# A change to a kernel

A Trainium2 kernel in raw Bass. Each change is traced through the code before it is run; then its result is given, and at the end why.

## The inputs

From the reference program:

~~~python
D_MODEL = 1024
BATCH = 1
SEQ = 512
DEPTH = 1
N_META = 16
BLOCK_Q = 128
EPS = 1e-6
NEG_INF = -1e30
SSM_WIDTH = D_MODEL // 2
SSM_GROUP = 16
SSM_GROUPS = SSM_WIDTH // SSM_GROUP
SSM_STATE = 64
DT_MIN = 1e-3
DT_MAX = 1e-1
ATT_HEADS = 4
QK_DIM = 64
V_DIM = 2 * QK_DIM
ATT_WIDTH = ATT_HEADS * V_DIM
QK_COLS = ATT_HEADS * 2 * QK_DIM
IN_COLS = SSM_WIDTH + 2 * QK_COLS + ATT_WIDTH + 2 * D_MODEL
SPLITS = (SSM_WIDTH,
          SSM_WIDTH + QK_COLS,
          SSM_WIDTH + 2 * QK_COLS,
          SSM_WIDTH + 2 * QK_COLS + ATT_WIDTH,
          SSM_WIDTH + 2 * QK_COLS + ATT_WIDTH + D_MODEL)
D_FF = ((8 * D_MODEL // 3 + 127) // 128) * 128
CONV_W = 3
DEPTH_2 = 2
GLA_HEADS = 4
GLA_DK = D_MODEL // 2 // GLA_HEADS
GLA_DV = D_MODEL // GLA_HEADS
GLA_GATE_RANK = 16
GLA_TAU = 16.0
GLA_CHUNK = 64
NSA_HEADS = 16
NSA_GROUPS = 4
NSA_HPG = NSA_HEADS // NSA_GROUPS
NSA_HEAD_DIM = D_MODEL // NSA_HEADS
CMP_BLOCK = 32
CMP_STRIDE = 16
CMP_HIDDEN = 256
SLC_BLOCK = 64
def setup_inputs(seed=0):
    out = dict(first_inputs(seed))
    for name, value in second_inputs(seed + 1).items():
        if name != "x":
            out[name + "_2"] = value
    return out
def setup_inputs(seed=0):
    import zlib
    import numpy as np
    out = dict(_drawn_inputs(seed))
    spreads = {}
    factors = {'ssm_a_re': 200.0,
     'ssm_glu_b': 8.0,
     'conv_b': 3.193,
     'gla_norm_g_2': 3.464,
     'nsa_cmp_pe_2': 3.792,
     'ssm_a_im': 10.739,
     'ssm_log_dt': 2.73,
     'ssm_b_re': 11.721,
     'ssm_b_im': 19.061,
     'ssm_c_re': 11.363,
     'ssm_c_im': 14.065}
    for name, (base, spread) in spreads.items():
        noise = np.random.default_rng([zlib.crc32(name.encode()), seed]).standard_normal(out[name].shape)
        drawn = base * np.exp(spread * noise) if base else spread * noise
        out[name] = __import__('jax').numpy.asarray(drawn.astype(out[name].dtype))
    for name, factor in factors.items():
        out[name] = (out[name] * factor).astype(out[name].dtype)
    return out
~~~

## The kernel

This version passes the check below. Parts that the changes do not touch are left out, as marked.

~~~python
from contextlib import ExitStack, contextmanager
import math
import numpy as np
import concourse.bass as bass
from concourse import mybir
F32 = mybir.dt.float32
I32 = mybir.dt.int32
U32 = mybir.dt.uint32
ALU = mybir.AluOpType
ACT = mybir.ActivationFunctionType
AX = mybir.AxisListType
P = 128
D = 1024
KD = D // P
SEQ = 512
META = 16
T1 = SEQ + META
HALF = T1 // 2
TT = SEQ // P
EPS = 1e-6
LN_EPS = 1e-5
# ... lines 22 to 29 left out
GH = 4
NH = 16
NG = 4
NCMP = 31
# ... lines 34 to 39 stand in the diff
    eye = np.eye(P, dtype=np.float32)
    c["ident"] = eye
    half = np.zeros((P, P), np.float32)
    half[:64, :64] = half[64:, 64:] = 1 / 64
    c["mean64"] = half
# ... lines 45 to 71 left out
    s["cos"], s["sin"] = rope(np.arange(SEQ))
    s["coscmp"], s["sincmp"] = rope(end)
    swap = np.zeros((P, P), np.float32)
    for b in (0, 64):
        for k in range(8):
# ... lines 77 to 86 stand in the diff
        for n in names:
            w = d[n].shape[1]
            out[n] = (at, at + w)
            at += w
# ... lines 91 to 98 left out
        ins.then_inc(self.sem, 1)
        self.eng.wait_ge(self.sem, self.n)
class Weights:
    def __init__(self, ring, landed, used):
# ... lines 103 to 108 stand in the diff
        self.total[n % RING] += 16 * len(parts)
        self.target.append(self.total[n % RING])
        return n
    def slot(self, n):
        return self.ring[:, n % RING, :]
    def retire(self, n, ins):
        ins.then_inc(self.used, 1)
        self.n_used += 1
        self.free[n] = (self.used, self.n_used)
    def retired_by(self, n, sem, value):
        self.free[n] = (sem, value)
# ... lines 120 to 129 stand in the diff
def slab_view(k, w):
    return lambda s: s[:, 0:k * w].rearrange("p (k w) -> p k w", k=k)
def tile_of(v, r=P):
    return v[0:r]
TILES1 = [(P, t, META + P * t) for t in range(TT)] + [(META, TT, 0)]
TILES2 = [(P, t, P * t) for t in range(TT)]
HALVES = ((0, HALF), (HALF, T1))
class Program:
    def __init__(self, nc, A, places1, places2, root):
        self.nc, self.A, self.p1, self.p2, self.root, self.stage_sems = nc, A, places1, places2, root, []
        self.ps = root.enter_context(nc.psum_tensor("ps", [P, 8, 512], F32))
# ... lines 141 to 150 stand in the diff
            yield ctx
    def recycle_semaphores(self):
        self.nc.clear_and_free_semaphores(self.stage_sems)
        self.stage_sems = []
        self.nc.all_engine_barrier()
    def sem(self, name):
        s = self.nc.alloc_semaphore(name=name)
        self.stage_sems.append(s)
        return s
    def sems(self, tag, *names):
        return [self.sem(f"{tag}_{x}") for x in names]
    def sb(self, ctx, name, shape, dt=F32):
        return ctx.enter_context(self.nc.sbuf_tensor(name, shape, dt))
    def const(self, which, name):
        a, b = (self.p1 if which == 1 else self.p2)[name]
        return self.A[f"const{which}"][:, a:b]
    def fm_slabs(self, w, c0, n, width=256):
        k = w.shape[0] // P
        return [self.W.add((slab_view(k, width), w[:, c0 + i * width:c0 + (i + 1) * width]
                            .rearrange("(k p) w -> p k w", p=P))) for i in range(n)]
    def tm_slabs(self, w, c0=0):
        return [self.W.add((slab_view(2, D), w[i * 256:(i + 1) * 256, c0:c0 + D]
                            .rearrange("(k p) w -> p k w", p=P))) for i in range(w.shape[0] // 256)]
    def cmp_slabs(self, w):
        return [self.W.add(*[(lambda s, h=h: s[64 * h:64 * h + 64, :].rearrange("p (k w) -> p k w", k=8),
# ... lines 176 to 191 stand in the diff
        self.n_glu = self.fm_slabs(A["ssm_glu_w"][0], 0, 1, 512)
        self.n_so, self.n_ao = [], []
        for i in range(2):
            self.n_so += self.fm_slabs(A["w_ssm_out"][0], i * 512, 1, 512)
            self.n_ao += self.fm_slabs(A["w_att_out"][0], i * 512, 1, 512)
# ... lines 197 to 208 left out
        self.n_moe = [self.moe_slabs(0)]
# ... lines 210 to 217 left out
    def fm_product(self, slab, kt, w, col, rhs, spans, done, m=P):
        v = slab_view(kt, w)(self.W.slot(slab))
        for bank, a, b in spans:
            for k in range(kt):
                ins = self.nc.tensor.matmul(self.ps[0:m, bank, 0:b - a], v[:, k, col:col + m], rhs(k, a, b),
                                            start=(k == 0), stop=(k == kt - 1))
        ins.then_inc(done, 1)
        return ins
    def tm_product(self, pe, slabs, lhsT, done, before=0, bank_free=None):
        n = 2 * len(slabs)
        for i, s in enumerate(slabs):
            self.W.arrived(pe, s)
            v = slab_view(2, D)(self.W.slot(s))
            for kk in range(2):
                k = 2 * i + kk
                for t in range(TT):
# ... lines 234 to 239 left out
                    if k == n - 1:
                        ins.then_inc(done, 1)
# ... lines 242 to 245 left out
    def norm_stage(self, tag, tiles, src, dst, dstT, kind, gam, bet, eps, loads=(), to_dram=None):
        nc, ps, W = self.nc, self.ps, self.W
        with self.new_stage() as ctx:
# ... lines 249 to 253 left out
            loaded, epsset, centred, rs, normed, turned, evac, dve_own, act_own = self.sems(
# ... lines 255 to 257 left out
            def _(act):
# ... lines 259 to 274 left out
                for i, (r, t, c0) in enumerate(tiles):
                    for hf in range(2):
                        act.wait_ge(turned, 2 * i + hf + 1)
                        v = ps[:, (2 * i + hf) % 8, :].rearrange("p (k c) -> p k c", k=4)[:, :, 0:r]
                        nc.scalar.copy(dstT[:, 4 * hf:4 * hf + 4, c0:c0 + r], v).then_inc(evac, 1)
# ... lines 280 to 324 left out
            def _(sp):
                W.send(sp)
                if to_dram is not None:
                    for i, (r, t, c0) in enumerate(tiles):
                        sp.wait_ge(normed, i + 1)
                        sp.dma_start(to_dram[t * P:(t + 1) * P, :], dst[:, t, :]).then_inc(self.out_stored, 16)
                    sp.wait_ge(self.out_stored, 16 * n)
    def s5_prepare(self, m, first_loads):
        nc, ps, W, A = self.nc, self.ps, self.W, self.A
        with self.new_stage() as ctx:
            ident = self.ident
# ... lines 336 to 343 left out
            loaded, par, padded, turned, sin_in, sin_out, own = self.sems(
# ... lines 345 to 362 left out
            def _(act):
                for to, frm in loads:
                    act.dma_start(to, frm).then_inc(loaded, 16)
                act.wait_ge(sin_in, 1)
                nc.scalar.activation(v["sn"], v["r"], ACT.Sin).then_inc(sin_out, 1)
                nc.scalar.activation(v["sh"], v["r"], ACT.Sin, scale=0.5).then_inc(sin_out, 1)
                for i in range(4):
                    act.wait_ge(turned, i + 1)
                    nc.scalar.copy(m["s5m"][:, i, :, :], ps[:, i, :].rearrange("p (t c) -> p t c", t=4))
            @block.vector
            def _(dve):
# ... lines 374 to 379 left out
                def reduce_by(x, parts):
                    src = x
                    for c in parts:
                        link(V.scalar_tensor_tensor(v["r"], v["kf"], -c, src, ALU.mult, ALU.add))
                        src = v["r"]
# ... lines 385 to 444 left out
            def _(pe):
                pe.wait_ge(loaded, 16 * (len(loads) + len(first_loads)))
                pe.wait_ge(padded, 1)
                for i in range(4):
                    for t in range(4):
                        src = bpad[:, i, 4 * t:4 * t + 4].rearrange("p j g c -> p (j g c)") if i < 2 else \
                            cpad[:, i - 2, t].rearrange("p g c -> p (g c)")
                        ins = nc.tensor.transpose(ps[:, i, t * P:(t + 1) * P], src, ident[:])
                    ins.then_inc(turned, 1)
            @block.sync
            def _(sp):
                for to, frm in first_loads:
                    sp.dma_start(to, frm).then_inc(loaded, 16)
                sp.wait_ge(loaded, 16 * (len(loads) + len(first_loads)))
                W.send(sp)
    def project_and_s5(self, m):
        nc, ps, W = self.nc, self.ps, self.W
# ... lines 462 to 565 left out
            def _(sp):
                W.send(sp)
    def qk_norm_stage(self, m):
        nc, ps, W, A = self.nc, self.ps, self.W, self.A
# ... lines 570 to 656 left out
            def _(sp):
                W.send(sp)
    def diff_attention(self, m):
        nc, ps, W = self.nc, self.ps, self.W
        units = [(hd, i) for hd in range(H1) for i in range(TT + 1)]
# ... lines 662 to 772 left out
            def _(sp):
                W.send(sp)
    def mix_stage(self, m):
        nc, ps, W, A = self.nc, self.ps, self.W, self.A
# ... lines 777 to 906 left out
            def _(sp):
                W.send(sp)
    def ffn_stage(self, hT, gT):
        nc, ps, W, A, h = self.nc, self.ps, self.W, self.A, self.h
# ... lines 911 to 985 left out
            def _(sp):
                W.send(sp)
    def first_block(self, stop=None):
        A, sb = self.A, self.sb
        with ExitStack() as ctx:
            m = {"hT": sb(ctx, "hT", [P, KD, T1]), "s5m": sb(ctx, "s5m", [P, 4, 4, P]),
                 "pw": sb(ctx, "pw", [P, 3, PAIRS, SC]), "dcol": sb(ctx, "dcol", [P, 4])}
            with ExitStack() as mid:
                m["qkvT"] = sb(mid, "qkvT", [P, 16, T1])
                m["gateT"] = sb(mid, "gateT", [P, 16, T1])
# ... lines 996 to 1021 left out
    def gla_project(self, m):
        nc, ps, W, A = self.nc, self.ps, self.W, self.A
        with self.new_stage() as ctx:
            sb = self.sb
            xT, qd, kn, kt = m["xT"], m["qd"], m["kn"], m["kt"]
# ... lines 1027 to 1031 left out
            X, mn, e = (sb(ctx, n, [P, GH, SEQ]) for n in ("gl_x", "gl_mn", "gl_e"))
# ... lines 1033 to 1093 left out
            def _(dve):
# ... lines 1095 to 1103 left out
                for hd in range(GH):
# ... lines 1105 to 1110 left out
                    V.tensor_tensor(mn[:, hd].rearrange("p (n t) -> p n t", t=64), c3,
                                    c3[:, :, 63:64].broadcast_to([P, 8, 64]), ALU.subtract).then_inc(dd_done, 1)
                dve.wait_ge(qk_out, 8)
                for hd in range(GH):
                    dve.wait_ge(eb_done, 2 * hd + 2)
                    V.tensor_copy(m["dec"][:, hd, :], e[:, hd].rearrange("p (n t) -> p n t", t=64)[:, :, 63]).then_inc(own, 1)
                    V.scalar_tensor_tensor(qd[:, hd], qd[:, hd], float(P) ** -0.5, e[:, hd], ALU.mult, ALU.mult).then_inc(own, 1)
# ... lines 1118 to 1123 left out
            def _(sp):
                W.send(sp)
    def gla_chunks(self, m):
        nc, ps, W = self.nc, self.ps, self.W
        with self.new_stage() as ctx:
# ... lines 1129 to 1134 left out
            loaded, zeroed, kt_done, kt_out, s_done, s_out, kv_done, st_done, o_done, o_out = self.sems(
                "gc", "loaded", "zeroed", "kt_done", "kt_out", "s_done", "s_out", "kv_done", "st_done", "o_done", "o_out")
            units = [(n, hd) for n in range(8) for hd in range(GH)]
            N = len(units)
            block = ctx.enter_context(nc.Block())
            def rows(n):
                return slice(64 * (n % 2), 64 * (n % 2) + 64)
            @block.tensor
            def _(pe):
# ... lines 1144 to 1148 left out
                for it in range(N + 2):
                    if it < N:
                        n, hd = units[it]
                        c = slice(64 * n, 64 * n + 64)
                        if it >= 2:
                            pe.wait_ge(s_out, it - 1)
# ... lines 1155 to 1162 left out
                    if u >= 0:
                        n, hd = units[u]
                        pe.wait_ge(s_out, u + 1)
# ... lines 1166 to 1176 left out
            def _(act):
                act.dma_start(mask[:], self.const(2, "glamask")).then_inc(loaded, 16)
                for t in range(TT):
                    act.wait_ge(kt_done, t + 1)
                    nc.scalar.copy(ktok[:, t, :], ps[:, t, :]).then_inc(kt_out, 1)
                for t in range(TT):
                    for hd in range(GH):
                        act.wait_ge(o_done, GH * (2 * t + 1) + hd + 1)
                        nc.scalar.copy(o[:, t, 256 * hd:256 * hd + 256], ps[:, 2 + hd, 0:256])\
                            .then_inc(o_out, 1)
            @block.vector
            def _(dve):
                V = nc.vector
                V.memset(S[:], 0.0).then_inc(zeroed, 1)
                dve.wait_ge(zeroed, 1)
                dve.wait_ge(loaded, 16)
                for it in range(N):
# ... lines 1194 to 1197 left out
                    V.copy_predicated(S[rows(n), it % 4, :], mask[rows(n), :].bitcast(U32), ps[rows(n), it % 2, 0:64])\
                        .then_inc(s_out, 1)
# ... lines 1200 to 1210 left out
            def _(sp):
                W.send(sp)
    def gla_out(self, m):
        nc, ps, W, A, h = self.nc, self.ps, self.W, self.A, self.h
        with self.new_stage() as ctx:
# ... lines 1216 to 1221 left out
            loaded, start, rs, o_ready, turned, t_out, y_done, y_out, own, actown = self.sems(
# ... lines 1223 to 1225 left out
            def _(pe):
                for t in range(TT):
                    pe.wait_ge(o_ready, t + 1)
                    for k in range(KD):
                        ins = nc.tensor.transpose(ps[:, 2 * t + k // 4, (k % 4) * P:(k % 4) * P + P], o[:, t, k * P:(k + 1) * P],
                                                  self.ident[:])
                    ins.then_inc(turned, 1)
                pe.wait_ge(t_out, TT)
                self.tm_product(pe, self.n_go, lambda k, t: oT[:, k, P * t:P * (t + 1)], y_done)
            @block.scalar
            def _(act):
                act.dma_start(gn[:], A["gla_norm_g_2"][0].partition_broadcast(P)).then_inc(loaded, 16)
# ... lines 1238 to 1245 left out
                for t in range(TT):
                    act.wait_ge(turned, t + 1)
                    nc.scalar.copy(oT[:, :, P * t:P * (t + 1)],
                                   ps[:, 2 * t:2 * t + 2, :].rearrange("p b (k c) -> p (b k) c", k=4)).then_inc(t_out, 1)
            @block.vector
            def _(dve):
                link = Chain(dve, own)
                V = nc.vector
                V.memset(eps[:], LN_EPS).then_inc(start, 1)
# ... lines 1255 to 1261 left out
                for t in range(TT):
                    dve.wait_ge(y_done, t + 1)
                    x = h[:, t, :].rearrange("p (a c) -> p a c", a=2)
                    V.scalar_tensor_tensor(x, x, ALPHA, ps[:, 2 * t:2 * t + 2, :], ALU.mult, ALU.add).then_inc(y_out, 1)
# ... lines 1266 to 1272 stand in the diff
            wr = sb(ctx, tag + "_wr", [P, KD, NE])
# ... lines 1274 to 1291 stand in the diff
                pe.wait_ge(loaded, 16 * len(loads))
                for t in range(TT):
                    for k in range(KD):
# ... lines 1295 to 1343 stand in the diff
                V = nc.vector
                def rank(dst, x, n, below):
                    link(V.memset(beats[:, :, 0:n, :], 0.0))
                    for c in range(4):
                        for a, b, op in ((0, c, ALU.is_gt), (c + 1, 4, ALU.is_ge)):
                            if a < b:
                                link(V.tensor_tensor(beats[:, c, 0:n, a:b], x[:, :, c:c + 1].broadcast_to([P, n, b - a]),
                                                     x[:, :, a:b], op))
                    for c in range(1, 4):
# ... lines 1353 to 1359 stand in the diff
                rank(by4(sel), by4(biased), 16, 2.0)
# ... lines 1361 to 1404 stand in the diff
                m = {"xT": xT, "qd": sb(gl, "qd", [P, GH, SEQ]), "kn": sb(gl, "kn", [P, GH, SEQ]),
                     "kt": sb(gl, "kt", [P, GH, SEQ]), "v": sb(gl, "gv", [P, TT, D]), "r": sb(gl, "gr", [P, TT, D]),
                     "dec": sb(gl, "dec", [P, GH, 8])}
                self.gla_project(m)
                m["o"] = sb(gl, "go", [P, TT, D])
                self.gla_chunks(m)
# ... lines 1411 to 1421 stand in the diff
            self.norm_stage("l1", TILES2, h, h, xT, "ln", g, b, LN_EPS, loads=ln_loads(0, 1))
            self.nsa(xT)
            if stop == "nsa":
# ... lines 1425 to 1431 stand in the diff
        with ExitStack() as ctx:
            m = {"xT": xT, "qT": sb(ctx, "nqT", [P, KD, SEQ]), "kd": sb(ctx, "nkd", [P, 2, NG, SEQ]),
                 "vsw": sb(ctx, "nvsw", [P, TT, 512]), "gates": sb(ctx, "ngates", [P, TT, 48]),
# ... lines 1435 to 1441 left out
    def nsa_project(self, m):
        nc, ps, W, A = self.nc, self.ps, self.W, self.A
        with self.new_stage() as ctx:
            sb = self.sb
            xT, kd = m["xT"], m["kd"]
            raw = sb(ctx, "np_raw", [P, 2, SEQ])
            t2 = sb(ctx, "np_t2", [P, 2, SEQ])
# ... lines 1449 to 1452 left out
            loaded, pr_done, raw_out, sw_done, rope_done, kc_out, v_done, v_out, g_done, g_out, dup, own, cosd = self.sems(
# ... lines 1454 to 1466 left out
            def _(pe):
# ... lines 1468 to 1510 left out
                ins.then_inc(g_done, 1)
                W.retired_by(self.n_gate, g_done, 1)
            @block.scalar
            def _(act):
                for to, frm in loads:
                    act.dma_start(to, frm).then_inc(loaded, 16)
                for it, (kind, n, i, what) in enumerate(tiles):
                    if kind == "rope":
# ... lines 1519 to 1523 left out
                        nc.scalar.copy(raw[:, r % 2], ps[:, it % 4, :]).then_inc(raw_out, 1)
                for t in range(TT):
                    act.wait_ge(v_done, t + 1)
                    nc.scalar.copy(m["vsw"][:, t, :], ps[:, (6 + t) % 8, :]).then_inc(v_out, 1)
                act.wait_ge(g_done, 1)
# ... lines 1529 to 1531 left out
            def _(dve):
# ... lines 1533 to 1536 left out
                for it, (kind, n, i, what) in enumerate(tiles):
                    if kind == "flat":
                        dve.wait_ge(pr_done, it + 1)
                        src = ps[:, it % 4, :].rearrange("p (n t) -> p n t", t=16)
# ... lines 1541 to 1554 left out
                    V.scalar_tensor_tensor(t2[:, 0], raw[:, s], scale, cos[:], ALU.mult, ALU.mult).then_inc(cosd, 1)
# ... lines 1556 to 1558 left out
                    if what[0] == "q":
                        V.tensor_tensor(m["qT"][:, what[1], :], t2[:, 0], t2[:, 1], ALU.add).then_inc(rope_done, 1)
# ... lines 1561 to 1573 left out
            def _(sp):
                W.send(sp)
                for j in range(2):
                    for i in range(2):
                        sp.wait_ge(rope_done, 8 + 2 * j + i + 1)
                        for g in range(2):
                            a, b = slice(64 * g, 64 * g + 64), slice(64 - 64 * g, 128 - 64 * g)
                            sp.dma_start(kd[b, j, 2 * i + g, :], kd[a, j, 2 * i + g, :]).then_inc(dup, 16)
                sp.wait_ge(dup, 16 * 8)
    def nsa_compress(self, m):
        nc, ps, W, A = self.nc, self.ps, self.W, self.A
        with self.new_stage() as ctx:
# ... lines 1586 to 1591 left out
            t1 = sb(ctx, "cm_t1", [P, 2 * C2])
            cs = sb(ctx, "cm_cs", [P, 2 * NCMP])
            swap = sb(ctx, "cm_swap", [P, P])
            loaded, h_done, h_out, k_done, k_out, sw_done, v_done, v_out, own = self.sems(
# ... lines 1596 to 1604 left out
            def _(pe):
                for kv in range(2):
                    for q in range(4):
# ... lines 1608 to 1610 left out
                        for p8 in range(8):
                            pos = 8 * q + p8
                            half, p16 = divmod(pos, 16)
# ... lines 1614 to 1640 left out
            def _(act):
                for to, frm in loads:
                    act.dma_start(to, frm).then_inc(loaded, 16)
                for kv in range(2):
                    act.wait_ge(h_done, kv + 1)
                    nc.scalar.activation(h1[:, kv].rearrange("p k a c -> p (k a) c"), ps[:, 4 * kv:4 * kv + 4, 0:C2], ACT.Silu)\
                        .then_inc(h_out, 1)
                act.wait_ge(k_done, 1)
                nc.scalar.copy(raw[:], ps[:, 0, 0:2 * C2]).then_inc(k_out, 1)
                act.wait_ge(v_done, 1)
                nc.scalar.copy(m["vc"][:].rearrange("p g d -> p (g d)"), ps[0:NCMP, 1, 0:256]).then_inc(v_out, 1)
            @block.vector
            def _(dve):
# ... lines 1654 to 1657 left out
                def by4(x):
                    return x.rearrange("p (g n) -> p g n", g=4)
# ... lines 1660 to 1667 left out
            def _(sp):
                W.send(sp)
    def nsa_attention(self, m):
        nc, ps, W = self.nc, self.ps, self.W
        with self.new_stage() as ctx:
# ... lines 1673 to 1681 left out
            loaded, s_done, c_read, maxed, exped, w_done, t_done, t_out, o_done, o_out, own = self.sems(
# ... lines 1683 to 1685 left out
            units = [(hd, i) for hd in range(NH) for i in range(TT)]
# ... lines 1687 to 1790 left out
            def _(sp):
                W.send(sp)
    def nsa_out(self, m):
        nc, ps, W, h = self.nc, self.ps, self.W, self.h
# ... lines 1795 to 1798 left out
            def _(pe):
                self.tm_product(pe, self.n_no, lambda k, t: m["xT"][:, k, P * t:P * (t + 1)], y_done)
            @block.vector
            def _(dve):
                for t in range(TT):
                    dve.wait_ge(y_done, t + 1)
                    x = h[:, t, :].rearrange("p (a c) -> p a c", a=2)
                    nc.vector.scalar_tensor_tensor(x, x, ALPHA, ps[:, 2 * t:2 * t + 2, :], ALU.mult, ALU.add).then_inc(y_out, 1)
            @block.sync
            def _(sp):
                W.send(sp)
def build(nc, A, out, places1, places2, stop=None):
# ... lines 1811 to 1819 left out
                def _(sp):
                    for n in range(K.W.sent - RING, K.W.sent):
                        K.W.arrived(sp, n)
# ... lines 1823 to 1830 left out
    arrays, A = {}, {}
# ... lines 1832 to 1836 left out
        A[name] = nc.dram_tensor(f"in_{name}", a.shape, _mybir.dt.from_np(a.dtype), kind="ExternalInput").ap()
# ... lines 1838 to 1841 left out
~~~

## The check

Each version is built for the chip and then run in the instruction-level simulator with its race detector on. The run must end, and the outputs must be finite and agree with the reference within bounds. A version can fail by a data race, a semaphore race, a deadlock, NaN or inf, wrong values, a read of memory that it has not written, or a refusal by the build. The simulator fills memory that was never written with NaN and refuses most reads of bytes that still belong to an earlier tile.

## Change 1, to the kernel above

~~~diff
--- before.py
+++ after.py
@@ -34,6 +34,9 @@
 NE = 16
 ALPHA = 4 ** 0.25
 EG = 4
+NGRP = NE // EG
+NB = SEQ // P + NGRP - 1
+XROW = D + EG
 RING = 6
 def constants():
     c = {}
@@ -77,10 +80,8 @@
             swap[b + k + 8, b + k] = 1
             swap[b + k, b + 8 + k] = 1
     s["swap"] = swap
-    pick = np.zeros((P, NE, P), np.float32)
-    for e in range(NE):
-        pick[e, e] = 1
-    s["pick"] = pick.reshape(P, -1)
+    s["before"] = (np.arange(P)[:, None] < np.arange(P)[None]).astype(np.float32)
+    s["block"] = np.broadcast_to(np.arange(NB, dtype=np.float32), (P, NB))
     c2 = np.concatenate(list(s.values()), 1)
     def places(d, names):
         at, out = 0, {}
@@ -103,6 +104,7 @@
         self.ring, self.landed, self.used = ring, landed, used
         self.parts, self.target, self.total = [], [], [0] * RING
         self.sent, self.n_used, self.free = 0, 0, {}
+        self.held = None
     def add(self, *parts):
         n = len(self.parts)
         self.parts.append(parts)
@@ -120,10 +122,12 @@
     def send(self, sp):
         while self.sent < len(self.parts) and (self.sent < RING or self.sent - RING in self.free):
             n = self.sent
+            if n == self.held:
+                break
             if n >= RING:
                 sp.wait_ge(*self.free[n - RING])
             for view, src in self.parts[n]:
-                sp.dma_start(view(self.slot(n)), src).then_inc(self.landed[n % RING], 16)
+                sp.dma_start(view(self.slot(n)), src() if callable(src) else src).then_inc(self.landed[n % RING], 16)
             self.sent += 1
     def arrived(self, pe, n):
         pe.wait_ge(self.landed[n % RING], self.target[n])
@@ -141,10 +145,14 @@
         self.ring = self.sb(root, "ring", [P, RING, 2048])
         self.ident = self.sb(root, "ident", [P, P])
         self.h = self.sb(root, "h", [P, TT + 1, D])
+        self.x_slots = nc.dram_tensor("x_slots", (NB * P, XROW), F32).ap()
+        self.y_slots = nc.dram_tensor("y_slots", (NB * P, D), F32).ap()
         self.W = Weights(self.ring, self.sems("slab_landed", *range(RING)), self.sem("slab_used"))
         self.out_stored = self.sem("out_stored")
         self.stage_sems = []
+        self.group = [None] * NB
         self.weight_order()
+        self.W.held = self.n_moe[0][0][0]
     @contextmanager
     def new_stage(self):
         with ExitStack() as ctx:
@@ -176,16 +184,25 @@
                               w[i * 512:(i + 1) * 512, :].rearrange("(k p) w -> p k w", p=64)) for h in range(2)])
                 for i in range(4)]
     def moe_slabs(self, l):
-        groups = []
-        for g in range(NE // EG):
-            gu, dn = [], []
-            for e in range(g * EG, g * EG + EG):
-                gu.append((self.fm_slabs(self.A["moe_w_gate_2"][l, e], 0, 1)[0],
-                           self.fm_slabs(self.A["moe_w_up_2"][l, e], 0, 1)[0]))
-            for e in range(g * EG, g * EG + EG):
-                dn += self.tm_slabs(self.A["moe_w_down_2"][l, e])
-            groups.append((gu, dn))
-        return groups
+        units = [[None] * 3 for _ in range(NB * EG)]
+        for it in range(len(units) + 2):
+            for u, down in ((it, False), (it - 2, True)):
+                if not 0 <= u < len(units):
+                    continue
+                blk, e = divmod(u, EG)
+                def expert(name, blk=blk, e=e):
+                    return self.A[name][l][bass.ds(self.group[blk] * EG + e, 1)]
+                if down:
+                    units[u][2] = self.W.add((slab_view(2, D), lambda expert=expert: expert("moe_w_down_2")
+                                              .rearrange("o (k p) w -> p (o k) w", p=P)))
+                    continue
+                for half in range(2):
+                    units[u][half] = self.W.add(*[
+                        (lambda s, j=j: s.rearrange("p (k w) -> p k w", k=4)[:, :, 256 * j:256 * j + 256],
+                         lambda name=name, half=half, expert=expert: expert(name)[:, 512 * half:512 * half + 512, :]
+                         .rearrange("o (k p) w -> p (o k) w", p=P))
+                        for j, name in enumerate(("moe_w_gate_2", "moe_w_up_2"))])
+        return units
     def weight_order(self):
         A = self.A
         self.n_in = self.fm_slabs(A["w_in"][0], 0, 16)
@@ -1266,7 +1283,7 @@
             @block.sync
             def _(sp):
                 W.send(sp)
-    def moe_stage(self, tag, groups, xT, pick):
+    def moe_stage(self, tag, units, next_held, xT, first):
         nc, ps, W, A, h = self.nc, self.ps, self.W, self.A, self.h
         with self.new_stage() as ctx:
             sb = self.sb
@@ -1274,18 +1291,33 @@
             br = sb(ctx, tag + "_br", [P, NE])
             s, biased, sel, w, gate = (sb(ctx, f"{tag}_{n}", [P, TT * NE]) for n in ("s", "biased", "sel", "w", "gate"))
             beats = sb(ctx, tag + "_beats", [P, 4, 16, 4])
-            gs = sb(ctx, tag + "_gs", [P, 16])
-            gsel = sb(ctx, tag + "_gsel", [P, 16])
+            gs, gsel, place = (sb(ctx, f"{tag}_{n}", [P, 16]) for n in ("gs", "gsel", "place"))
             ws = sb(ctx, tag + "_ws", [P, 2, TT])
-            gateT = sb(ctx, tag + "_gateT", [NE, SEQ])
-            sg, t1 = (sb(ctx, f"{tag}_{n}", [P, 2, SEQ]) for n in ("sg", "t1"))
-            hT = sb(ctx, tag + "_hT", [P, 2 * EG, SEQ])
-            loaded, lg_done, s_out, gate_done, gt_done, gt_out, gu_done, b_done, sg_out, h_done, y_done, y_out, own = self.sems(
-                tag, "loaded", "lg_done", "s_out", "gate_done", "gt_done", "gt_out", "gu_done", "b_done", "sg_out",
-                "h_done", "y_done", "y_out", "own")
+            before, ones = sb(ctx, tag + "_before", [P, P]), sb(ctx, tag + "_ones", [P, P])
+            count, nblk, first_blk = (sb(ctx, f"{tag}_{n}", [P, NGRP]) for n in ("count", "nblk", "first_blk"))
+            blockno, gidf = sb(ctx, tag + "_blockno", [P, NB]), sb(ctx, tag + "_gidf", [P, NB])
+            gid = sb(ctx, tag + "_gid", [P, NB], I32)
+            slotf = sb(ctx, tag + "_slotf", [P, TT])
+            slot = sb(ctx, tag + "_slot", [P, TT], U32)
+            rows = sb(ctx, tag + "_rows", [P, TT, XROW])
+            xb = sb(ctx, tag + "_xb", [P, 2, XROW])
+            gw = sb(ctx, tag + "_gw", [P, 2, EG])
+            xbT = sb(ctx, tag + "_xbT", [P, 2, KD, P])
+            sg = sb(ctx, tag + "_sg", [P, 2, 256])
+            hb = sb(ctx, tag + "_hb", [P, 2, 256])
+            hT = sb(ctx, tag + "_hT", [P, 2, 2, P])
+            yb = sb(ctx, tag + "_yb", [P, 2, D])
+            yg = sb(ctx, tag + "_yg", [P, TT, D])
+            (loaded, zeroed, ones_set, rows_in, lg_done, s_out, g_done, cum_done, gid_done, slot_done, sent, xt_done, xt_out,
+             gu_done, sg_out, h_done, t_done, t_out, d_done, y_out, y_in, h_out, own) = self.sems(
+                tag, "loaded", "zeroed", "ones_set", "rows_in", "lg_done", "s_out", "g_done", "cum_done", "gid_done", "slot_done",
+                "sent", "xt_done", "xt_out", "gu_done", "sg_out", "h_done", "t_done", "t_out", "d_done",
+                "y_out", "y_in", "h_out", "own")
+            x_in, y_stored = self.sems(tag + "_x_in", 0, 1), self.sems(tag + "_y_stored", 0, 1)
             loads = [(wr[:], A["moe_w_router_2"].rearrange("(k p) e -> p k e", p=P)),
-                     (br[:], A["moe_b_router_2"].partition_broadcast(P))]
-            NGR = len(groups)
+                     (br[:], A["moe_b_router_2"].partition_broadcast(P)),
+                     (before[:], self.const(2, "before")), (blockno[:], self.const(2, "block"))]
+            NU = len(units)
             block = ctx.enter_context(nc.Block())
             @block.tensor
             def _(pe):
@@ -1295,49 +1327,135 @@
                         ins = nc.tensor.matmul(ps[:, 0, NE * t:NE * (t + 1)], xT[:, k, P * t:P * (t + 1)], wr[:, k, :],
                                                start=(k == 0), stop=(k == KD - 1))
                 ins.then_inc(lg_done, 1)
-                pe.wait_ge(gate_done, 1)
-                for t in range(TT):
-                    ins = nc.tensor.transpose(ps[0:NE, 7, P * t:P * (t + 1)], gate[:, NE * t:NE * (t + 1)], self.ident[:])
-                ins.then_inc(gt_done, 1)
-                for g, (gu, dn) in enumerate(groups):
-                    for e, slabs in enumerate(gu):
-                        ee = g * EG + e
-                        for i in range(2):
-                            y = 2 * ee + i
-                            if e == 0 and g:
-                                pe.wait_ge(y_out, TT * (g - 1) + i + 1)
-                            if y >= 2:
-                                pe.wait_ge(h_done, y - 1)
-                            else:
-                                pe.wait_ge(s_out, 1)
-                            b = 2 * (y % 2)
-                            for j, n in enumerate(slabs):
-                                W.arrived(pe, n)
-                                self.fm_product(n, KD, 256, i * P, lambda k, a, c: xT[:, k, a:c], [(b + j, 0, SEQ)], gu_done)
-                                if i == 1:
-                                    W.retired_by(n, gu_done, 2 * y + j + 1)
-                            if i == 0:
-                                if e == 0 and g:
-                                    pe.wait_ge(y_out, TT * (g - 1) + 3)
-                                if ee == 0:
-                                    pe.wait_ge(gt_out, 1)
-                                nc.tensor.matmul(ps[:, 4 + ee % 2, :], pick[:, ee, :], gateT[:], start=True, stop=True)\
-                                    .then_inc(b_done, 1)
-                    pe.wait_ge(h_done, 2 * EG * (g + 1))
-                    if g:
-                        pe.wait_ge(y_out, TT * g)
-                    self.tm_product(pe, dn, lambda k, t: hT[:, k, P * t:P * (t + 1)], y_done, before=TT * g)
+                pe.wait_ge(g_done, 1)
+                pe.wait_ge(ones_set, 1)
+                for t in range(TT):
+                    nc.tensor.matmul(ps[:, 1, 4 * t:4 * t + 4], before[:], gsel[:, 4 * t:4 * t + 4], start=True, stop=(t == 0))
+                    for t2 in range(t):
+                        nc.tensor.matmul(ps[:, 1, 4 * t:4 * t + 4], ones[:], gsel[:, 4 * t2:4 * t2 + 4], start=False,
+                                         stop=(t2 == t - 1))
+                for t in range(TT):
+                    ins = nc.tensor.matmul(ps[:, 1, 16:20], ones[:], gsel[:, 4 * t:4 * t + 4], start=(t == 0), stop=(t == TT - 1))
+                ins.then_inc(cum_done, 1)
+                def turn_x(blk, q):
+                    if q == 0:
+                        pe.wait_ge(x_in[blk % 2], 16 * (blk // 2 + 1))
+                    if 2 * blk + q:
+                        pe.wait_ge(xt_out, 2 * blk + q)
+                    for k in range(4):
+                        ins = nc.tensor.transpose(ps[:, 7, P * k:P * (k + 1)], xb[:, blk % 2, P * (4 * q + k):P * (4 * q + k + 1)],
+                                                  self.ident[:])
+                    ins.then_inc(xt_done, 1)
+                turn_x(0, 0)
+                turn_x(0, 1)
+                for it in range(NU + 2):
+                    if it < NU:
+                        blk, e = divmod(it, EG)
+                        if e == 0:
+                            pe.wait_ge(xt_out, 2 * blk + 2)
+                        if it >= 2:
+                            pe.wait_ge(h_done, it - 1)
+                        elif it == 1:
+                            pe.wait_ge(slot_done, 1)
+                        for half in range(2):
+                            n = units[it][half]
+                            W.arrived(pe, n)
+                            v = slab_view(4, 512)(W.slot(n))
+                            for k in range(4):
+                                ins = nc.tensor.matmul(ps[:, it % 2, :], xbT[:, blk % 2, 4 * half + k, :], v[:, k, :],
+                                                       start=(half == 0 and k == 0), stop=(half == 1 and k == 3))
+                            if half == 0:
+                                W.retire(n, ins)
+                        ins.then_inc(gu_done, 1)
+                        W.retired_by(n, gu_done, it + 1)
+                        if e in (1, 2) and blk + 1 < NB:
+                            turn_x(blk + 1, e - 1)
+                    u = it - 1
+                    if 0 <= u < NU:
+                        pe.wait_ge(h_done, u + 1)
+                        if u:
+                            pe.wait_ge(t_out, u)
+                        for k in range(2):
+                            ins = nc.tensor.transpose(ps[:, 2, P * k:P * (k + 1)], hb[:, u % 2, P * k:P * (k + 1)], self.ident[:])
+                        ins.then_inc(t_done, 1)
+                    u = it - 2
+                    if u >= 0:
+                        blk, e = divmod(u, EG)
+                        n = units[u][2]
+                        W.arrived(pe, n)
+                        pe.wait_ge(t_out, u + 1)
+                        if e == 0 and blk >= 2:
+                            pe.wait_ge(y_out, blk - 1)
+                        v = slab_view(2, D)(W.slot(n))
+                        for k in range(2):
+                            for hf in range(2):
+                                ins = nc.tensor.matmul(ps[:, 3 + 2 * (blk % 2) + hf, :], hT[:, u % 2, k, :],
+                                                       v[:, k, 512 * hf:512 * hf + 512], start=(e == 0 and k == 0),
+                                                       stop=(e == EG - 1 and k == 1))
+                        ins.then_inc(d_done, 1)
+                        W.retired_by(n, d_done, u + 1)
             @block.scalar
             def _(act):
                 for to, frm in loads:
                     act.dma_start(to, frm).then_inc(loaded, 16)
+                for t in range(TT):
+                    nc.scalar.copy(rows[:, t, 0:D], h[:, t, :]).then_inc(rows_in, 1)
                 act.wait_ge(lg_done, 1)
                 nc.scalar.activation(s[:], ps[:, 0, 0:TT * NE], ACT.Sigmoid).then_inc(s_out, 1)
-                for y in range(2 * NE):
-                    act.wait_ge(gu_done, 2 * y + 1)
-                    if y >= 2:
-                        act.wait_ge(h_done, y - 1)
-                    nc.scalar.activation(sg[:, y % 2], ps[:, 2 * (y % 2), :], ACT.Silu).then_inc(sg_out, 1)
+                def load_x(blk):
+                    if blk >= 2:
+                        act.wait_ge(xt_done, 2 * (blk - 1))
+                        act.wait_ge(h_done, EG * (blk - 1))
+                    act.dma_start(xb[:, blk % 2, :], self.x_slots[P * blk:P * (blk + 1), :]).then_inc(x_in[blk % 2], 16)
+                def copy_x(blk, q):
+                    act.wait_ge(xt_done, 2 * blk + q + 1)
+                    nc.scalar.copy(xbT[:, blk % 2, 4 * q:4 * q + 4, :].rearrange("p k c -> p (k c)"), ps[:, 7, :])\
+                        .then_inc(xt_out, 1)
+                act.wait_ge(sent, 16 * (TT + (NB if first else 0)))
+                load_x(0)
+                load_x(1)
+                copy_x(0, 0)
+                copy_x(0, 1)
+                for it in range(NU + 1):
+                    if it < NU:
+                        blk, e = divmod(it, EG)
+                        act.wait_ge(gu_done, it + 1)
+                        if it >= 2:
+                            act.wait_ge(h_done, it - 1)
+                        nc.scalar.activation(sg[:, it % 2], ps[:, it % 2, 0:256], ACT.Silu).then_inc(sg_out, 1)
+                        if e in (1, 2) and blk + 1 < NB:
+                            copy_x(blk + 1, e - 1)
+                    u = it - 1
+                    if u >= 0:
+                        act.wait_ge(t_done, u + 1)
+                        if u >= 2:
+                            act.wait_ge(d_done, u - 1)
+                        nc.scalar.copy(hT[:, u % 2].rearrange("p k c -> p (k c)"), ps[:, 2, 0:256]).then_inc(t_out, 1)
+                        if u % EG == EG - 1 and u // EG + 2 < NB:
+                            load_x(u // EG + 2)
+            @block.gpsimd
+            def _(pool):
+                if first:
+                    nc.gpsimd.memset(yg[:, 0:2, :], 0.0).then_inc(zeroed, 1)
+                    pool.wait_ge(zeroed, 1)
+                    z = yg[:, 0:2, :].rearrange("p a c -> p (a c)")[:, 0:XROW]
+                    for blk in range(NB):
+                        pool.dma_start(self.x_slots[P * blk:P * (blk + 1), :], z).then_inc(sent, 16)
+                base = 16 * NB if first else 0
+                if first:
+                    pool.wait_ge(sent, base)
+                pool.wait_ge(slot_done, 1)
+                for t in range(TT):
+                    nc.gpsimd.indirect_dma_start(self.x_slots, bass.IndirectOffsetOnAxis(slot[:, t:t + 1], 0),
+                                                 rows[:, t, :], None).then_inc(sent, 16)
+                for blk in range(NB):
+                    pool.wait_ge(y_out, blk + 1)
+                    pool.dma_start(self.y_slots[P * blk:P * (blk + 1), :], yb[:, blk % 2, :]).then_inc(y_stored[blk % 2], 16)
+                for i in range(2):
+                    pool.wait_ge(y_stored[i], 16 * ((NB + 1 - i) // 2))
+                for t in range(TT):
+                    nc.gpsimd.indirect_dma_start(yg[:, t, :], None, self.y_slots,
+                                                 bass.IndirectOffsetOnAxis(slot[:, t:t + 1], 0)).then_inc(y_in, 16)
             @block.vector
             def _(dve):
                 link = Chain(dve, own)
@@ -1353,7 +1471,8 @@
                         link(V.tensor_tensor(beats[:, 0, 0:n, :], beats[:, 0, 0:n, :], beats[:, c, 0:n, :], ALU.add))
                     link(V.tensor_scalar(dst, beats[:, 0, 0:n, :], below, None, ALU.is_lt))
                 def by4(x, n=16):
-                    return x[:].rearrange("p (a b) -> p a b", a=n)
+                    return x[:, :].rearrange("p (a b) -> p a b", a=n)
+                V.memset(ones[:], 1.0).then_inc(ones_set, 1)
                 dve.wait_ge(loaded, 16 * len(loads))
                 dve.wait_ge(s_out, 1)
                 link(V.tensor_tensor(by4(biased, TT), by4(s, TT), br[:].unsqueeze(1).broadcast_to([P, TT, NE]), ALU.add))
@@ -1361,44 +1480,71 @@
                 link(V.tensor_tensor(w[:], sel[:], biased[:], ALU.mult))
                 link(V.reduce_sum(gs[:], by4(w), AX.X))
                 rank(by4(gsel, 4), by4(gs, 4), 4, 1.0)
+                link(V.tensor_copy(place[:], gsel[:]))
+                link(V.tensor_copy(gs[:], gsel[:]))
+                V.tensor_copy(count[:, 0:1], gsel[:, 0:1]).then_inc(g_done, 1)
+                dve.wait_ge(g_done, 1)
                 link(V.tensor_tensor(w[:], sel[:], s[:], ALU.mult))
-                link(V.tensor_tensor(by4(w), by4(w), gsel[:].unsqueeze(2).broadcast_to([P, 16, 4]), ALU.mult))
+                link(V.tensor_tensor(by4(w), by4(w), gs[:].unsqueeze(2).broadcast_to([P, 16, 4]), ALU.mult))
                 link(V.reduce_sum(ws[:, 0], by4(w, TT), AX.X))
                 link(V.reciprocal(ws[:, 1], ws[:, 0]))
-                V.tensor_tensor(by4(gate, TT), by4(w, TT), ws[:, 1].unsqueeze(2).broadcast_to([P, TT, NE]), ALU.mult)\
-                    .then_inc(gate_done, 1)
-                dve.wait_ge(gt_done, 1)
-                V.tensor_copy(gateT[:], ps[0:NE, 7, :]).then_inc(gt_out, 1)
-                for y in range(2 * NE):
-                    g, u = divmod(y, 2 * EG)
-                    dve.wait_ge(sg_out, y + 1)
-                    dve.wait_ge(gu_done, 2 * y + 2)
-                    dve.wait_ge(b_done, y // 2 + 1)
-                    if y:
-                        dve.wait_ge(h_done, y)
-                    link(V.tensor_tensor(t1[:, y % 2], sg[:, y % 2], ps[:, 2 * (y % 2) + 1, :], ALU.mult))
-                    V.tensor_tensor(hT[:, u, :], t1[:, y % 2], ps[:, 4 + (y // 2) % 2, :], ALU.mult).then_inc(h_done, 1)
-                    if u == 2 * EG - 1:
-                        for t in range(TT):
-                            dve.wait_ge(y_done, TT * g + t + 1)
-                            if g:
-                                dve.wait_ge(y_out, TT * (g - 1) + t + 1)
-                            x = h[:, t, :].rearrange("p (a c) -> p a c", a=2)
-                            V.scalar_tensor_tensor(x, x, ALPHA if g == 0 else 1.0, ps[:, 2 * t:2 * t + 2, :],
-                                                   ALU.mult, ALU.add).then_inc(y_out, 1)
+                link(V.tensor_tensor(by4(gate, TT), by4(w, TT), ws[:, 1].unsqueeze(2).broadcast_to([P, TT, NE]), ALU.mult))
+                link(V.reduce_sum(rows[:, :, D:XROW], gate[:].rearrange("p (t g e) -> p t e g", t=TT, g=NGRP), AX.X))
+                dve.wait_ge(cum_done, 1)
+                link(V.tensor_copy(count[:], ps[:, 1, 16:20]))
+                link(V.tensor_scalar(nblk[:], count[:], 0.0, None, ALU.is_gt))
+                for k in range(1, SEQ // P):
+                    link(V.scalar_tensor_tensor(nblk[:], count[:], float(P * k), nblk[:], ALU.is_gt, ALU.add))
+                link(V.memset(first_blk[:], 0.0))
+                for g in range(1, NGRP):
+                    link(V.tensor_tensor(first_blk[:, g:g + 1], first_blk[:, g - 1:g], nblk[:, g - 1:g], ALU.add))
+                link(V.tensor_scalar(gidf[:], blockno[:], first_blk[:, 1:2], None, ALU.is_ge))
+                for g in range(2, NGRP):
+                    link(V.scalar_tensor_tensor(gidf[:], blockno[:], first_blk[:, g:g + 1], gidf[:], ALU.is_ge, ALU.add))
+                V.tensor_copy(gid[:], gidf[:]).then_inc(gid_done, 1)
+                link(V.tensor_scalar(first_blk[:], first_blk[:], float(P), None, ALU.mult))
+                link(V.tensor_tensor(by4(gs, TT), by4(ps[:, 1, 0:16], TT), first_blk[:].unsqueeze(1).broadcast_to([P, TT, NGRP]),
+                                     ALU.add))
+                link(V.tensor_tensor(gs[:], gs[:], place[:], ALU.mult))
+                link(V.reduce_sum(slotf[:], by4(gs, TT), AX.X))
+                dve.wait_ge(rows_in, TT)
+                V.tensor_copy(slot[:], slotf[:]).then_inc(slot_done, 1)
+                for it in range(NU):
+                    blk, e = divmod(it, EG)
+                    dve.wait_ge(sg_out, it + 1)
+                    if e == 0:
+                        dve.wait_ge(x_in[blk % 2], 16 * (blk // 2 + 1))
+                        link(V.tensor_copy(gw[:, blk % 2, :], xb[:, blk % 2, D:XROW]))
+                    if it >= 2:
+                        dve.wait_ge(t_done, it - 1)
+                    V.scalar_tensor_tensor(hb[:, it % 2], sg[:, it % 2], gw[:, blk % 2, e:e + 1], ps[:, it % 2, 256:512],
+                                           ALU.mult, ALU.mult).then_inc(h_done, 1)
+                    done = [it - 3] if it < NU - 1 else [it]
+                    for u in done:
+                        if u >= 0 and u % EG == EG - 1:
+                            blk = u // EG
+                            dve.wait_ge(d_done, u + 1)
+                            if blk >= 2:
+                                dve.wait_ge(y_stored[blk % 2], 16 * (blk // 2))
+                            V.tensor_copy(yb[:, blk % 2, :].rearrange("p (a c) -> p a c", a=2),
+                                          ps[:, 3 + 2 * (blk % 2):5 + 2 * (blk % 2), :]).then_inc(y_out, 1)
+                for t in range(TT):
+                    dve.wait_ge(y_in, 16 * TT)
+                    V.scalar_tensor_tensor(h[:, t, :], h[:, t, :], ALPHA, yg[:, t, :], ALU.mult, ALU.add).then_inc(h_out, 1)
             @block.sync
             def _(sp):
+                sp.wait_ge(gid_done, 1)
+                self.group = [sp.value_load(gid[0:1, b:b + 1], min_val=0, max_val=NGRP - 1) for b in range(NB)]
+                W.held = next_held
                 W.send(sp)
     def second_block(self, out, stop=None):
         A, sb = self.A, self.sb
         with ExitStack() as ctx:
             xT = sb(ctx, "xT", [P, KD, SEQ])
-            pick = sb(ctx, "pick", [NE, NE, P])
             g, b = sb(ctx, "ln_g", [P, D]), sb(ctx, "ln_b", [P, D])
             h = self.h
             def ln_loads(i, j):
                 return [(g[:], A["ln_g_2"][i, j].partition_broadcast(P)), (b[:], A["ln_b_2"][i, j].partition_broadcast(P))]
-            pa, pb = self.p2["pick"]
             self.recycle_semaphores()
             self.norm_stage("x0", TILES2, h, None, xT, None, None, None, 0.0)
             with ExitStack() as gl:
@@ -1411,11 +1557,10 @@
                 self.gla_out(m)
             if stop == "gla":
                 return
-            pick_load = [(pick[:], A["const2"][0:NE, pa:pb].rearrange("p (e c) -> p e c", e=NE))]
-            self.norm_stage("l0", TILES2, h, h, xT, "ln", g, b, LN_EPS, loads=ln_loads(0, 0) + pick_load)
+            self.norm_stage("l0", TILES2, h, h, xT, "ln", g, b, LN_EPS, loads=ln_loads(0, 0))
             if stop == "ln0":
                 return
-            self.moe_stage("m0", self.n_moe[0], xT, pick)
+            self.moe_stage("m0", self.n_moe[0], self.n_moe[1][0][0], xT, True)
             if stop == "moe0":
                 return
             self.recycle_semaphores()
@@ -1425,7 +1570,7 @@
                 return
             self.recycle_semaphores()
             self.norm_stage("l2", TILES2, h, h, xT, "ln", g, b, LN_EPS, loads=ln_loads(1, 0))
-            self.moe_stage("m1", self.n_moe[1], xT, pick)
+            self.moe_stage("m1", self.n_moe[1], None, xT, False)
             self.norm_stage("l3", TILES2, h, h, None, "ln", g, b, LN_EPS, loads=ln_loads(1, 1), to_dram=out[0])
     def nsa(self, xT):
         A, sb, h = self.A, self.sb, self.h
~~~

### Trace

1. The diff, hunk by hunk.
 - Constants: NGRP=4, NB=4+3=7, XROW=1028.
 - `pick` gives way to the tables `before` and `block`.
 - `Weights` gets `held`. `send` breaks there, and sources may be callables.
 - `Program` gets DRAM `x_slots` and `y_slots` (896 rows), `group`, and a first `held`.
 - `moe_slabs` now makes 28 units, each with two gate/up half slabs and one down slab, addressed by a register.
 - `moe_stage` has new tiles and semaphores, PSUM banks 0 to 7, a scatter and a gather on the Pool queue.
 - `second_block` passes held indices and drops `pick`.

2. Routing. `before[k,m]=1` for k<m, so `matmul(ps[:,1,4t:4t+4], before, gsel)` gives an exclusive prefix. The `ones` matmuls add the earlier tiles, and columns 16:20 hold totals. Does a later `start=True` in bank 1 spoil an open sum? Each column group is complete before the next opens, and bit clearing leaves data alone. `nblk` is a ceiling over 128. With 512 tokens in four groups, at most 7 blocks result, so slots stay below 896.

3. Rows. `rows[:, t, 0:D]` comes from the Scalar engine (`rows_in`), and columns 1024:1028 from `reduce_sum` over g of `p t e g`. The Vector engine waits `rows_in` 4 before `slot_done`, and Pool waits `slot_done`. Are unoccupied slots unwritten? On `first`, 7 DMAs zero every row and Pool waits `sent` 112 before scattering. The second stage meets old finite rows. Scalar waits 176, or 64 when not first; these are full totals, so partial DMA counts cannot satisfy them.

4. PSUM banks 0 and 1. Unit 0 writes bank 0 after `g_done`, which follows the sigmoid's `s_out`. Unit 1 waits `slot_done`, after the last Vector read of bank 1. Unit 2 waits `h_done` 1; the Vector step waited `sg_out` 1, so both readers of bank 0 are finished. Unit 27 waits `h_done` 26. Bank 2 is guarded by `t_done`/`t_out`, bank 7 by `xt_done`/`xt_out`. Banks 3 to 6 alternate by block, with `y_out` >= blk-1: unit 8 waits 1.

5. Does the unit pipeline stall? The Vector engine evacuates block 0 at it=6 waiting `d_done` 4. PE performs u=3 at it=5 and needs only `h_done` 5 there, already given. The last trips are it=26 for u=23 and it=27 for u=27. PE finishes u=27 at it=29 without a further Vector step. For x, `load_x(2)` follows u=3 at it=4, before PE's `turn_x(2,0)` at it=5. That wait closes.

6. Double buffers. `hb` waits `t_done` it-1. `hT` waits `d_done` u-1. `xb` waits `xt_done` and `h_done` of the older block, which also covers the `gw` read. `yb` waits `y_stored` 16*(blk//2). Pool's final waits are 64 and 48, for four and three stores. The gather then writes `yg`, and the final Vector add waits `y_in` 64.

7. Slab order. `moe_slabs` adds gate/up of it, then down of it-2, and PE uses them in that order. Each half slab is 4x256 columns for gate and for up, 2048 floats in all. `slab_view(4,512)` reads [gate|up] per k. Half 0 is retired through `used`, half 1 through `gu_done`, and down through `d_done`. The `o k` grouping carries a size-one `o`; the Trainium skill does not say how the builder merges it, so no finding rests on it.

8. Holding back in m0. `held` is the first slab of layer 0. Stages up to l0 stop there. m0 waits `gid_done`, loads seven registers, and sends its first slab after `sp.wait_ge(*self.free[n - RING])`. Those six predecessors were retired in the gla stages. The last `recycle_semaphores` before m0 stands at the start of `second_block`, so their semaphores still hold their counts. m0 closes.

9. Holding back in m1. `W.held = next_held` is the first slab of layer 1. The nsa stages and l2 all stop there at the latest. What do the first six m1 slabs wait for? `free[n-6]`, the final six slabs used before it. Between their use and m1 stands `self.recycle_semaphores()`, directly before the l2 norm. It does `clear_and_free_semaphores(self.stage_sems)`. Any of those six that was retired by a stage semaphore now has a wait on a semaphore set to zero and given back.

10. Which of the six are such? `W.used` is created before `self.stage_sems = []`, so slabs retired with `W.retire` are safe. `nsa_out` runs `tm_product(pe, self.n_no, ...)`, four slabs. In `tm_product` the last slab's last matmul already carries `ins.then_inc(done, 1)`. Everywhere printed, a slab whose last matmul already increments a stage semaphore is retired by `retired_by` on that semaphore: `W.retired_by(n, gu_done, ...)`, `W.retired_by(self.n_gate, g_done, 1)`. The argument `before=TT * g` in the old call fits a target of `done` at before+TT. The retiring lines of `tm_product` (242 to 245) are left out, as is the order of the nsa slabs, so this is an inference from printed usage. It gives `free[last n_no] = (y_done, 4)`.

11. Before the change, `nsa_out`'s own `W.send(sp)` issued the six following slabs inside that stage, before the recycle, while `y_done` was live. Now `if n == self.held: break` moves that wait to m1. The cleared `y_done` has no producer left. If the last n_no slab is slab n0-1, the wait blocks slab n0+5, half 1 of unit 2. PE stops at it=2 in `W.arrived`; units 0 and 1 finish, nothing else moves, and SP waits for 4 for ever. If its number were handed to an l2 or m1 semaphore, the wait would be met or missed by unrelated increments.

12. After m0 the same question: m0's `send` runs past its own down slabs, because layer 1 lies beyond the nsa weights. All m0 waits on `gu_done` and `d_done`, and six slabs ahead, are issued inside m0 before its recycle. That place is sound.

13. Operands. Pool touches only SBUF and DRAM. No Vector instruction takes two tensor inputs from PSUM. SBUF growth is moderate: `rows` 16448 bytes, `yg` 16384, `xb` 8224, `xbT` and `yb` 8192 each, while `pick`, `hT` and `gateT` go.

14. Weighing. The routing and the unit pipeline hold. The fault is the slab wait deferred past the recycle before l2, met on every schedule if the hidden retirement is as inferred. The forecast is a hang in the second MoE stage; a fault through a reused number is the nearer alternative, and a pass remains if all six slabs were retired through `used`.

Verdict before the run: it deadlocks (chance of passing: 35 in 100).

### Result

The version deadlocked.

~~~text
DeadlockException: Deadlock detected!
simulate(): machine quiescent with 25 timeline(s) still parked — deadlock:
  Core 0: SP is stuck at I-15508 (FusedRegOps, just before kernel.py:130): cm_h_done (Sem131) is 0 and must be >= 2. Everything found on this core that adds to it has run; PE I-9793 (Matmult, kernel.py:1763) is the last in program order.
  Core 0: PL is stuck at I-14430 (DMACopy, kernel.py:1453): m1_y_out (Sem136) is 0 and must be >= 1. DVE I-14592 (TensorCopy, kernel.py:1529) would add 1, but comes 16 instructions after
~~~

## Trying a fix

Step 9 found this fault. `SP` in the second MoE stage waits for `cm_h_done` (Sem131) >= 2, likely a compress slab's retirement, and reads 0 after `recycle_semaphores`. The cut message's `m1_y_out` 0 of 1 belongs to Pool, further down the same stall.

~~~diff
--- before.py
+++ after.py
@@ -124,6 +124,10 @@
             n = self.sent
             if n == self.held:
+                for k in range(n - RING, n):
+                    if self.free.get(k) is not None:
+                        sp.wait_ge(*self.free[k])
+                        self.free[k] = None
                 break
-            if n >= RING:
+            if n >= RING and self.free[n - RING] is not None:
                 sp.wait_ge(*self.free[n - RING])
             for view, src in self.parts[n]:
~~~

At the held slab, SP now waits out each of the six predecessors in the stage that retires it, before the recycle, and later skips those waits. This covers both MoE stages, `y_done` included. In the printed stages no PE work needs a DMA that SP issues after `W.send`, so no new cycle is expected. The remaining risk is a fault in the second MoE stage that the hang hid, or a left-out line that uses `free`. Chance of passing: 85 in 100.

The patched version passed the check.

The pass bears out that the deferred slot waits were the fault; it was not run on a chip. The patch cures it: SP meets those waits before the recycle that clears their semaphores, while the expert slabs stay held. From the stage where sending reaches the held slab, SP also sits out the uses of the slots it will refill later. Setting the entries that name cleared semaphores to `None` in `recycle_semaphores`, after its barrier, would be another place to mend. "Likely a compress slab's retirement" rests on left-out lines.

## Why change 1 failed

A wait for at least a count on a cleared semaphore, with no increment left to run, never ends. That follows from `clear_and_free_semaphores(self.stage_sems)` and from the message. The Trainium skill's page on debugging hangs lists unsatisfiable semaphore waits as a cause, so a chip would hang too (not run). Before the change nothing was held, so the `W.send(sp)` calls inside the nsa stages met these waits while their semaphores lived.

The trace in hindsight. Steps 9 to 11 decided it: a slot wait deferred past the recycle before l2. The mechanism is right; the semaphore is not.

Step 11 is false in "the wait blocks slab n0+5" and "PE stops at it=2": SP is parked on a compress-stage count before any `y_done` wait. If the four `n_no` slabs of step 10 come last, that compress slab is n0-6 or n0-5, so n0 or n0+1 is blocked and unit 0 cannot finish; "units 0 and 1 finish" fails too. This placing is likely, not printed. Under it, step 11 is also wrong that `nsa_out` issued all six following slabs before the change: the slab behind the compress slab went out in the compress stage. "SP waits for 4 for ever" is false in any case, since the message gives a wait for 2.

Step 10 rested on left-out retiring lines, and its `y_done` entry remains unconfirmed by the runs. The message names the old stage's semaphore and finds no increment of it still to run. The pass of the patched version shows no second fault behind the hang. Step 13 has a slip that decides nothing: `hT` does not go, it shrinks from `[P, 2 * EG, SEQ]` to `[P, 2, 2, P]`.

To carry over. When a change holds back queued loads, list the semaphore each deferred slot wait names and check whether a clear-and-free of stage semaphores now falls between its increments and the wait.
